# Out-projection Winograd quads rescheduled: three quads per half instead of two, activation sums built earlier, and the scratch and mT pools opened sooner

A Trainium2 kernel in Tile, reviewed for correctness before it was run.

## The reference

~~~python
import jax, jax.numpy as jnp
from jax import lax
import numpy as np
D_MODEL = 2048
BATCH = 1
SEQ = 256
DEPTH = 1
GRID_W = 64
GM_GROUPS = 8
GM_HEAD = 128
GM_WIDTH = GM_GROUPS * GM_HEAD
CHUNK = 128
NA_HEADS = 16
NA_HEAD_DIM = 64
NA_WIDTH = NA_HEADS * NA_HEAD_DIM
NA_KR = 8
NA_KC = 16
N_BRANCH = 2
IN_COLS = 2 * GM_WIDTH + 3 * NA_WIDTH + N_BRANCH * D_MODEL
D_FF = 5504
CONV_W = 3
RMS_EPS = 1e-6
LN_EPS = 1e-5
NEG_INF = -1e30
kernel_name = "hybrid_gmlp_natten_convffn_encoder"
def rms_norm(x, g):
    xf = x.astype(jnp.float32)
    y = xf * lax.rsqrt(jnp.mean(xf * xf, axis=-1, keepdims=True) + RMS_EPS)
    return (y * g.astype(jnp.float32)).astype(x.dtype)
def gmlp_branch(uv, ln_g, ln_b, w_s, b_s):
    b, t, _ = uv.shape
    uv = jax.nn.gelu(uv)
    u, v = jnp.split(uv, 2, axis=-1)
    vf = v.astype(jnp.float32)
    mu = jnp.mean(vf, axis=-1, keepdims=True)
    var = jnp.mean(jnp.square(vf - mu), axis=-1, keepdims=True)
    v = ((vf - mu) * lax.rsqrt(var + LN_EPS) * ln_g.astype(jnp.float32)
         + ln_b.astype(jnp.float32)).astype(u.dtype)
    v = v.reshape(b, t // CHUNK, CHUNK, GM_GROUPS, GM_HEAD)
    mixed = jnp.einsum('gpq,bnqgc->bnpgc', w_s, v) + b_s.T[None, None, :, :, None]
    return u * mixed.reshape(b, t, GM_WIDTH)
def neighbourhood_attn(q, k, v, rpb):
    b, t, _ = q.shape
    rows = t // GRID_W
    kr = min(NA_KR, rows)
    def to_grid(z):
        return z.reshape(b, rows, GRID_W, NA_HEADS, NA_HEAD_DIM).transpose(0, 3, 1, 2, 4)
    qg, kg, vg = to_grid(q), to_grid(k), to_grid(v)
    r = jnp.arange(rows)
    row_start = jnp.clip(r - kr // 2, 0, rows - kr)
    row_idx = row_start[:, None] + jnp.arange(kr)[None, :]
    k_blk = kg[:, :, row_idx]
    v_blk = vg[:, :, row_idx]
    c = jnp.arange(GRID_W)
    col_start = jnp.clip(c - NA_KC // 2, 0, GRID_W - NA_KC)
    in_win = (c[None, :] >= col_start[:, None]) & (c[None, :] < col_start[:, None] + NA_KC)
    dr_i = (row_idx - r[:, None]) + (NA_KR - 1)
    dc_i = jnp.clip(c[None, :] - c[:, None], -(NA_KC - 1), NA_KC - 1) + (NA_KC - 1)
    bias = rpb.astype(jnp.float32)[:, dr_i[:, None, :, None], dc_i[None, :, None, :]]
    bias = jnp.where(in_win[None, None, :, None, :], bias, NEG_INF)
    scale = NA_HEAD_DIM ** -0.5
    s = jnp.einsum('bhrcd,bhrikd->bhrcik', qg.astype(jnp.float32),
                   k_blk.astype(jnp.float32)) * scale + bias[None]
    p = jax.nn.softmax(s.reshape(b, NA_HEADS, rows, GRID_W, kr * GRID_W), axis=-1)
    p = p.reshape(b, NA_HEADS, rows, GRID_W, kr, GRID_W)
    o = jnp.einsum('bhrcik,bhrikd->bhrcd', p, v_blk.astype(jnp.float32))
    return o.transpose(0, 2, 3, 1, 4).reshape(b, t, NA_WIDTH).astype(q.dtype)
def mixer_block(x, g_norm, w_in, ln_g, ln_b, w_s, b_s, rpb, w_branch, w_out):
    h = rms_norm(x, g_norm)
    proj = h @ w_in
    uv, qkv, gates = jnp.split(proj, [2 * GM_WIDTH, 2 * GM_WIDTH + 3 * NA_WIDTH], axis=-1)
    q, k, v = jnp.split(qkv, 3, axis=-1)
    y_a = gmlp_branch(uv, ln_g, ln_b, w_s, b_s)
    y_b = neighbourhood_attn(q, k, v, rpb)
    g_a, g_b = jnp.split(jax.nn.sigmoid(gates), 2, axis=-1)
    merged = g_a * (y_a @ w_branch[:GM_WIDTH]) + g_b * (y_b @ w_branch[GM_WIDTH:])
    return x + merged @ w_out
def conv_ffn(x, g_norm, w_up, conv_k, conv_b, w_down):
    h = rms_norm(x, g_norm)
    up = h @ w_up
    t = up.shape[1]
    pad = jnp.pad(up, ((0, 0), (1, 1), (0, 0)))
    up = (pad[:, :t] * conv_k[0] + pad[:, 1:t + 1] * conv_k[1]
          + pad[:, 2:t + 2] * conv_k[2] + conv_b)
    gate, val = jnp.split(up, 2, axis=-1)
    return x + (jax.nn.silu(gate) * val) @ w_down
def setup_inputs(seed: int = 0) -> dict:
    key = jax.random.key(seed)
    ks = jax.random.split(key, 17)
    f32 = jnp.float32
    n = lambda k, s: jax.random.normal(k, s, f32)
    return {
        "x": n(ks[0], (BATCH, SEQ, D_MODEL)),
        "norm_mix": 1.0 + 0.1 * n(ks[1], (DEPTH, D_MODEL)),
        "w_in": n(ks[2], (DEPTH, D_MODEL, IN_COLS)) * D_MODEL ** -0.5,
        "gm_ln_g": 1.0 + 0.1 * n(ks[3], (DEPTH, GM_WIDTH)),
        "gm_ln_b": 0.01 * n(ks[4], (DEPTH, GM_WIDTH)),
        "gm_w_s": n(ks[5], (DEPTH, GM_GROUPS, CHUNK, CHUNK)) * CHUNK ** -0.5,
        "gm_b_s": 1.0 + 0.1 * n(ks[6], (DEPTH, GM_GROUPS, CHUNK)),
        "na_rpb": 0.5 * n(ks[7], (DEPTH, NA_HEADS, 2 * NA_KR - 1, 2 * NA_KC - 1)),
        "w_branch": n(ks[8], (DEPTH, GM_WIDTH + NA_WIDTH, D_MODEL)) * GM_WIDTH ** -0.5,
        "w_out": n(ks[9], (DEPTH, D_MODEL, D_MODEL)) * D_MODEL ** -0.5,
        "norm_ffn": 1.0 + 0.1 * n(ks[10], (DEPTH, D_MODEL)),
        "w_up": n(ks[11], (DEPTH, D_MODEL, 2 * D_FF)) * D_MODEL ** -0.5,
        "conv_k": n(ks[12], (DEPTH, CONV_W, 2 * D_FF)) * CONV_W ** -0.5,
        "conv_b": 0.01 * n(ks[13], (DEPTH, 2 * D_FF)),
        "w_down": n(ks[14], (DEPTH, D_FF, D_MODEL)) * D_FF ** -0.5,
        "norm_final": 1.0 + 0.1 * n(ks[15], (D_MODEL,)),
    }
def reference(x, norm_mix, w_in, gm_ln_g, gm_ln_b, gm_w_s, gm_b_s, na_rpb, w_branch, w_out,
              norm_ffn, w_up, conv_k, conv_b, w_down, norm_final):
    for l in range(DEPTH):
        x = mixer_block(x, norm_mix[l], w_in[l], gm_ln_g[l], gm_ln_b[l], gm_w_s[l], gm_b_s[l],
                        na_rpb[l], w_branch[l], w_out[l])
        x = conv_ffn(x, norm_ffn[l], w_up[l], conv_k[l], conv_b[l], w_down[l])
    return rms_norm(x, norm_final)
_drawn_inputs = setup_inputs
def setup_inputs(seed=0):
    import zlib
    import numpy as np
    out = dict(_drawn_inputs(seed))
    spreads = {}
    factors = {'gm_ln_b': 8.0, 'conv_b': 8.0}
    for name, (base, spread) in spreads.items():
        noise = np.random.default_rng([zlib.crc32(name.encode()), seed]).standard_normal(out[name].shape)
        drawn = base * np.exp(spread * noise) if base else spread * noise
        out[name] = __import__('jax').numpy.asarray(drawn.astype(out[name].dtype))
    for name, factor in factors.items():
        out[name] = (out[name] * factor).astype(out[name].dtype)
    return out
~~~

## The kernel before

This version passed the check below.

Parts that the change does not touch are left out, as marked.

~~~python
from contextlib import ExitStack
import concourse.bass as bass
import concourse.tile as tile
from concourse import mybir
from concourse._compat import with_exitstack
from concourse.masks import make_identity
F32 = mybir.dt.float32
F32R = mybir.dt.float32r
AF = mybir.ActivationFunctionType
OP = mybir.AluOpType
AX = mybir.AxisListType
PSUM = bass.MemoryType.PSUM
T = 256
D = 2048
NT = T // 128
KD = D // 128
GMW = 1024
GMG = 8
HEADS = 16
NAW = 1024
DFF = 5504
NF = DFF // 128
IN_COLS = 2 * GMW + 3 * NAW + 2 * D
U0, V0, Q0, K0, VA0, GA0, GB0 = 0, 1024, 2048, 3072, 4096, 5120, 7168
RPB_R, RPB_C = 15, 31
NEG = -1e30
ROWS = T // 64
NBLK = 4
WIN = 32
WIN0 = (0, 8, 24, 32)
UNION = 40
HPG = 4
RUN = (ROWS - 1) * RPB_C + WIN
RMS_EPS = 1e-6
LN_EPS = 1e-5
LOAD_AHEAD = 5
SPLIT_AHEAD = 3
WAKE = 17
V_QUADS, V_ORDER = ((5, 6), (0, 1, 6, 7, 8, 9, 10, 11, 12, 13, 2, 3, 4, 5, 14, 15))
VA_QUADS, VA_ORDER = ((2, 4, 6), (6, 7, 0, 1, 2, 3, 10, 11, 4, 5, 14, 15, 12, 13, 8, 9))
X_TURN = ((0, 0), (3, 1), (1, 2), (4, 2), (5, 3), (2, 4), (6, 6), (7, 9))
SPLIT_TO = (3, 4, 4, 7, 8, 8, 11, 12, 12)
STATS_AT, NORM_AT, LN_AT, LATE_AT, ATTN_AT = ((7, 8, 10, 11, 13, 14, 15, 16), 17, 31, 33, 2)
LOAD_ROWS, LOAD_WS, LOAD_LN, LOAD_LATE = ((8, 11, 14, 17), 30, (24, 26, 28), 20)
GELU_AT = (21, 18)
X_SUMS = ((1, 3, 4), (2, 6, 9), (6, 18, 19))
GATE_PAIRS = (2, 4, 6)
GATE_QUADS = ((2, 4, 6), (1, 3, 5))
GATE_ORDER = (tuple(range(16)), (0, 1, 4, 5, 2, 3, 8, 9, 6, 7, 12, 13, 10, 11, 14, 15))
OUT_PAIRS = (3, 5)
OUT_QUADS = ((3, 5), (1, 3))
OUT_ORDER = (tuple(range(16)), (0, 1, 6, 7, 2, 3, 10, 11, 4, 5, 8, 9, 12, 13, 14, 15))
TURN_X2 = (13, 1)
Y_GAP = 224
DOWN_PAIRS = (3, 5, 7, 9, 10, 12, 14, 16, 17, 19)
DOWN_QUADS = (DOWN_PAIRS, (2, 4, 6, 8, 9, 11, 13, 14, 16, 18))
@with_exitstack
def trunk_kernel(ctx, tc, x, x_t, vecs, w_in, ln_g, ln_b, w_st, b_s, rpb, w_branch, w_out, w_up, w_down,
                 norm_final, out):
    nc = tc.nc
    ctx.enter_context(tc.manual_schedule())
    def pool(name, side="left", bufs=1, space=None):
        kw = {} if space is None else {"space": space}
        st = ExitStack()
        p = st.enter_context(tc.tile_pool(name=name, bufs=bufs, side=side, reuse_waits="tile", **kw))
        return p, st
    def keep(name, side="left", bufs=1, space=None):
        p, st = pool(name, side, bufs, space)
        ctx.push(st)
        return p
    psum = keep("psum", bufs=8, space=PSUM)
    const = keep("const")
    wpool = keep("weights")
    tmp = keep("tmp")
    hpool = keep("hT")
    ypool, y_st = pool("yT", "right")
    junk = tmp.tile([128, 512], F32, name="junk")
    def bank():
        return psum.tile([128, 512], F32, name="bank")
    pieces = []
    def plan(src, row0, nk, blocks):
        first = len(pieces)
        for k in range(0, nk, 2):
            pieces.append((src, row0 + k * 128, min(2, nk - k), blocks, 128 * src.shape[-1]))
        return first
    def plan_wide(src, row0, order, c0):
        first = len(pieces)
        for k in order:
            pieces.append((src, row0 + k * 128, 2, (c0, 512, 1, 0), 512))
        return first
    raw, split_t = {}, {}
    whole, units = {}, {}
    n_loaded = [0]
    n_split = [0]
    def load_to(n):
        while n_loaded[0] < min(n, len(pieces)):
            i = n_loaded[0]
            n_loaded[0] += 1
            if i in preload:
                for f in preload[i]:
                    f()
            src, r0, kn, (c0, cn, nb, cs), step = pieces[i]
            w = wpool.tile([128, 2, 512], F32, name="wraw", bufs=LOAD_AHEAD)
            ld = src.shape[-1]
            if i == 0:
                for k in range(kn):
                    nc.sync.dma_start(w[:, k, :cn], src[r0:r0 + 128, c0 + k * step:c0 + k * step + cn])
            elif nb == 1:
                nc.sync.dma_start(
                    w[:, :kn, :cn],
                    bass.AP(tensor=src.tensor, offset=src.offset + r0 * ld + c0,
                            ap=[[ld, 128], [step, kn], [1, cn]]))
            else:
                for b in range(nb):
                    nc.sync.dma_start(
# ... lines 116 to 121 left out
    def split_to(n):
        while n_split[0] < min(n, len(pieces)):
# ... lines 124 to 127 left out
            h = wpool.tile([128, 2, 512], F32R, name="whi", bufs=SPLIT_AHEAD + 1)
            l = wpool.tile([128, 2, 512], F32R, name="wlo", bufs=SPLIT_AHEAD + 1)
# ... lines 130 to 138 left out
            elif i:
                part(slice(0, kn))
            else:
                part(slice(0, 1))
                x_split(1)
# ... lines 144 to 153 left out
    def begin(i):
        cur[0] = i
        load_to(i + LOAD_AHEAD)
        if i < len(SPLIT_TO):
            run_tasks(i)
            split_to(SPLIT_TO[i])
        else:
            split_to(i + SPLIT_AHEAD + 1)
            run_tasks(i)
# ... lines 163 to 188 left out
    def products(g, ps, i, b, h, l):
        kind, n0, nk, m, acts, done = g
        k0 = 2 * (i - n0)
        for kk in range(min(2, nk - k0)):
            k = k0 + kk
            a = acts(k)
            st, sp = k == 0, k == nk - 1
            p = ps[b][:, :m]
            xh = a[:, 0, b * 128:(b + 1) * 128]
            xl = a[:, 1, b * 128:(b + 1) * 128]
            nc.tensor.matmul(p, xh, h[:, kk, :m], start=st, stop=False)
            nc.tensor.matmul(p, xl, h[:, kk, :m], start=False, stop=False)
            nc.tensor.matmul(p, xh, l[:, kk, :m], start=False, stop=sp)
    lows = []
    def run_group(g, by_block=0):
        kind, n0, nk, m, acts, done = g
        nblk = NT if kind == "nat" else m // 128
        n1 = n0 + (nk + 1) // 2
        ps = None
# ... lines 208 to 220 left out
        for b in range(nblk):
# ... lines 222 to 225 left out
            done(ps, b)
    def wide(src, row0, order, c0, acts, quads, room, done, sums=None, odd=None, stored=None, split_room=None):
        n0 = plan_wide(src, row0, order, c0)
        boxes = {}
        for n, q in enumerate(quads):
            i = n0 + 2 * q
            own = odd if odd and n % 2 else split_room or room
            whole[i] = whole[i + 1] = None
            units[i], units[i + 1] = 1, 2
            b = boxes[q] = {}
            if stored:
                b["acts"] = {}
                at(i - 4, lambda b=b, k=order[2 * q]: stored(k // 2, b["acts"]))
            else:
                b["acts"] = sums[order[2 * q]]
            at(i - 3, lambda i=i, b=b: weight_sums(i, b, room))
            at(i - 2, lambda b=b, own=own: weight_sums_split(b, own))
        return ("wide", n0, order, acts, quads, boxes, done)
    def sum_acts_at(i, j, box, pair, room, name, early=False):
        at(i, lambda: act_sums(pair(), box, room, early))
        at(j, lambda: act_sums_split(box, room, name))
    def triple(p, x, h, l, st, sp):
        xh, xl = x
        nc.tensor.matmul(p, xh, h, start=st, stop=False)
        nc.tensor.matmul(p, xl, h, start=False, stop=False)
        nc.tensor.matmul(p, xh, l, start=False, stop=sp)
# ... lines 252 to 257 left out
    def act_sums(a, box, room, early):
        w = room("f", F32)
        f = w[:, 0].rearrange("p (k t) -> p k t", k=2)
        if early:
            for kk in range(2):
                nc.scalar.activation(f[:, kk], xr[:, 2 * a + kk], AF.Copy, scale=gmix[:, 2 * a + kk:2 * a + kk + 1])
        else:
            nc.vector.tensor_add(f, a[:, :, 0, :].bitcast(F32), a[:, :, 1, :].bitcast(F32))
        act_blocks(w[:, 1], *(f[:, k, t * 128:(t + 1) * 128] for k in range(2) for t in range(2)))
# ... lines 267 to 292 left out
    def run_wide(g, tail=0):
        kind, n0, order, acts, quads, boxes, done = g
        n1 = n0 + len(order)
        P = C = None
# ... lines 297 to 302 left out
        for i in range(n0, n1 - tail):
            begin(i)
            q, r = divmod(i - n0, 2)
            if C is None:
                c = [bank() for _ in range(4)]
                C = [c[:2], c[2:]]
            if q not in quads:
                for t, c in ((0, 0), (0, 1), (1, 0), (1, 1)) if i > 1 else ((0, 0), (1, 0), (0, 1), (1, 1)):
                    plain(i, t, c)
                split_t.pop(i)
                continue
            st, sp = q == quads[0], q == quads[-1]
            k, k1 = order[2 * q:2 * q + 2]
            if r == 0:
                if st:
                    P = [bank() for _ in range(4)]
                (h0, l0), (h1, l1) = split_t[i], split_t[i + 1]
                triple(P[0], x_of(k, 0), h0[:, 0], l0[:, 0], st, sp)
                triple(C[0][0], x_of(k1, 0), h1[:, 0], l1[:, 0], False, False)
                triple(C[0][1], boxes[q]["acts"]["s"][3], h1[:, 1], l1[:, 1], False, False)
# ... lines 323 to 325 left out
            S, W = boxes[q]["acts"]["s"], boxes[q]["t"]
            triple(P[1], S[1], *W[1], st, sp)
            triple(P[3], S[0], *W[3], st, sp)
            triple(P[2], S[2], *W[2], st, sp)
            triple(C[1][0], x_of(k1, 1), *W[4], False, False)
            if sp:
# ... lines 332 to 347 left out
    ident = const.tile([128, 128], F32)
    make_identity(nc, ident)
    xin, xin_st = pool("xin")
    xs = xin.tile([128, NT, D], F32)
    xr = xin.tile([128, KD, T], F32, name="xr")
# ... lines 353 to 357 left out
    gmix = const.tile([128, KD], F32)
    gffn = const.tile([128, KD], F32)
    ck = const.tile([128, 4, 2 * NF], F32)
# ... lines 361 to 367 left out
    one = const.tile([128, 1], F32)
# ... lines 369 to 377 left out
    def rstd(name, ssum, n, eps):
        w = ssum.shape[-1]
        a = const.tile([128, w], F32, name=name + "_a")
        r = const.tile([128, w], F32, name=name + "_r")
        s = const.tile([128, w], F32, name=name + "_s")
# ... lines 383 to 390 left out
    def bcast_cols(r):
        rb = const.tile([128, T], F32, name="rb")
# ... lines 393 to 398 left out
    def split_pair(p, dsts, gs):
        for kk in range(2):
            nc.scalar.activation(dsts[kk][:, 0, :], p[:, kk * T:(kk + 1) * T], AF.Copy,
                                 scale=1.0 if gs is None else gs[:, kk:kk + 1])
        for kk in range(2):
            hi, lo, v = dsts[kk][:, 0, :].bitcast(F32), dsts[kk][:, 1, :], p[:, kk * T:(kk + 1) * T]
            if gs is None:
                nc.vector.tensor_sub(lo, v, hi)
            else:
                nc.vector.scalar_tensor_tensor(lo, v, gs[:, kk:kk + 1], hi, op0=OP.mult, op1=OP.subtract)
    def split_plain(p, dst):
        nc.scalar.activation(dst[:, 0, :], p, AF.Copy)
        nc.vector.tensor_sub(dst[:, 1, :], p, dst[:, 0, :].bitcast(F32))
    def new_pair(p, name):
        t = p.tile([128, 2, 2, T], F32R, name=name)
# ... lines 414 to 426 left out
    yT = []
    first_rooms = ("t13", "t24", "h13", "h24", "l13", "l24", "s0", "s1", "s2")
    def first_room(name, dt):
        return ypool.tile([128, 2, 512], dt, name=f"y{first_rooms.index('t13' if name == 'f' else name)}")
    def open_y():
        for k in range(KD // 2):
            yT.extend(new_pair(ypool, f"y{k}"))
        ypool.tile([128, Y_GAP // 4], F32, name="gap")
# ... lines 435 to 445 left out
    def add_sums(ps, x):
        for t in range(NT):
            for c in range(2):
                (nc.vector.tensor_sub if c else nc.vector.tensor_add)(x[t][c], ps[t][c], x[t][c])
    def ev_v_sums(P, i):
        def go():
            v = gm_pool["v"] = [gm_pool["p"].tile([128, GMW], F32, name=f"vg{t}") for t in range(NT)]
# ... lines 453 to 455 left out
    def ev_v(ps, i):
        add_sums(ps, gm_pool["v4"])
        su = gm_pool["sum"] = const.tile([128, NT], F32, name="vsum")
# ... lines 459 to 464 left out
    def ln_stats():
        i = cur[0]
        nm = const.tile([128, NT], F32, name="nmu")
        s2 = const.tile([128, NT], F32, name="vs2")
        s4 = const.tile([128, NT, 2], F32, name="vs4")
        nr = const.tile([128, NT], F32, name="nmr")
# ... lines 471 to 494 left out
    def ev_u(j):
        def done(ps, i):
            G = gm_pool["p"]
            if j == 0:
                gm_pool["u"] = [G.tile([128, T], F32, name=f"u{b}") for b in range(8)]
# ... lines 500 to 509 left out
    def combine(ps):
        outs = []
        bs = []
        for p in ps:
            t = tmp.tile([128, T], F32, name="tb", bufs=3)
            nc.scalar.activation(t, p[:, T:], AF.Copy)
            a = tmp.tile([128, T], F32, name="ta", bufs=6)
# ... lines 517 to 519 left out
    def mix(g):
# ... lines 521 to 524 left out
        y = gm_pool["p"].tile([128, T], F32, name="ya", bufs=1)
# ... lines 526 to 555 left out
    def ev_qk(j):
        def done(ps, i):
            a = combine(ps)
            rows_of = (slice(0, 64), slice(64, 128))
            def spread(b):
                A = at_pool["p"]
                q, k, hp = a[b], a[2 + b], 2 * j + b
                KL = at_pool["kl"]
                nc.vector.tensor_mul(q, q, st1["rb"])
                nc.vector.tensor_mul(k, k, st1["rb"])
                Q, K = [], []
                for s in range(2):
                    own, oth = rows_of[s], rows_of[1 - s]
                    qs = A.tile([128, T], F32R, name=f"qs{s}")
                    ks = A.tile([128, T], F32R, name=f"ks{s}")
# ... lines 571 to 582 left out
    def bias_start(i, g):
        A = at_pool["p"]
        runs = []
        def load(b, r):
            t, half = divmod(b, 2)
            if b % 2 == 0 and r == 0:
                runs.append(A.tile([128, HPG, 128], F32, name=f"run{t}"))
# ... lines 590 to 594 left out
        def keep_window(b):
# ... lines 596 to 599 left out
            high = {0: 22, NBLK - 1: 38}.get(b, 30)
            sides = [(1, -4 * low, 0, 16 if b == NBLK - 1 else WIN), (-1, 4 * high + 3, 16 if b == 0 else 0, WIN)]
            if b == NBLK - 1:
                sides = sides[::-1]
            def select(dst, src, n, side):
                sign, base, k0, k1 = side
                nc.gpsimd.affine_select(out=dst[:, :, k0:k1], in_=src[:, :, k0:k1] if src is dst else src,
                                        pattern=[[0, n], [4 * sign, k1 - k0]], compare_op=OP.is_ge, fill=NEG,
                                        base=base + 4 * sign * k0, channel_multiplier=sign)
# ... lines 609 to 615 left out
        def mask(t):
            if t == 0:
                at_pool["bias", g] = A.tile([128, NT, HPG, 128], F32, name="bias")
# ... lines 619 to 624 left out
    def attend(hp, i):
        A = at_pool["p"]
        box = {}
        def scores():
            Q, K, KL = at_pool.pop(("qk", hp))
# ... lines 630 to 637 left out
            sc = A.tile([128, 2, NT, 128], F32, name="sc", bufs=2)
# ... lines 639 to 647 left out
            mx = const.tile([128, 2, NT], F32, name="mx", bufs=2)
            sm = const.tile([128, 2, NT], F32, name="sm", bufs=2)
# ... lines 650 to 665 left out
        def turn():
            sc = box["p"]
            pT = A.tile([128, 2, NT, 128], F32, name="pT", bufs=1)
# ... lines 669 to 678 left out
            for b in range(NBLK):
                for s in range(2):
                    h, q = 2 * hp + s, (b % 2) * 64
                    nc.tensor.matmul(pp[s * 64:(s + 1) * 64, b * 64:(b + 1) * 64],
                                     at_pool["v"][:, b, h * 64:(h + 1) * 64], pT[:, s, b // 2, q:q + 64],
                                     start=True, stop=True, skip_group_check=True)
            at_pool["done"] = at_pool.get("done", 0) + 1
            y = yT[GMG + hp]
            nc.scalar.activation(in_blocks(y[:, 0, :]), packed(pp[:, :T]), AF.Copy)
            nc.vector.tensor_sub(in_blocks(y[:, 1, :]), packed(pp[:, :T]), in_blocks(y[:, 0, :]).bitcast(F32))
        at(i, scores)
        at(i + 1, soft)
        at(i + 2, weigh)
        at(i + 5, turn)
        at(i + 8, apply)
    mg = {}
    def gate_tile(br):
        mg["t", br] = mg["p"].tile([128, NT, 1024], F32, name=f"g{br}")
    def ev_gate(br, j):
        def done(ps, i):
            if j == 0:
                gate_tile(br)
            g = mg[br, j] = mg["t", br][:, :, j * 512:(j + 1) * 512]
            for t in range(NT):
                nc.scalar.activation(g[:, t, :], ps[t], AF.Sigmoid, scale=st1["r"][:, t:t + 1])
        return done
    def ev_gate_sums(br):
        def done(P, i):
            def go():
                gate_tile(br)
                mg["x", br] = [[mg["t", br][:, t, c * 512:(c + 1) * 512] for c in range(2)] for t in range(NT)]
                post_sums(P, mg["x", br], junk)
            at(i + 1, go)
        return done
    def ev_gate_wide(br):
        def done(ps, i):
            g = mg["t", br]
            add_sums(ps, mg["x", br])
            def sigmoid():
                for t in range(NT):
                    nc.scalar.activation(g[:, t, :], g[:, t, :], AF.Sigmoid, scale=st1["r"][:, t:t + 1])
            at(i + 1, sigmoid)
            for c in range(2):
                mg[br, 2 + c] = g[:, :, c * 512:(c + 1) * 512]
        return done
    def ev_branch(br, j):
        def done(ps, i):
            g = mg[br, j]
            for t in range(NT):
                nc.vector.tensor_mul(g[:, t, :], ps[t], g[:, t, :])
            if br == 1:
                for t in range(NT):
                    nc.vector.tensor_add(g[:, t, :], g[:, t, :], mg[0, j][:, t, :])
                at(i + 2, lambda: turn_m(j))
        return done
    def open_m(half):
        p, mg["m_st", half] = pool(f"mT{half}")
        for c in range(half * 4, half * 4 + 4):
            mg["mT"] += new_pair(p, f"m{c}")
            mg["pairs"].append(pair_of[p, f"m{c}"])
    mg["mT"], mg["pairs"] = [], []
    def turn_m(j):
        if j == 2:
            open_m(1)
        g = mg[1, j]
        for k2 in range(2):
            p = bank()
            for kk in range(2):
                c = k2 * 2 + kk
                for t in range(NT):
                    nc.tensor.transpose(p[:, kk * T + t * 128:kk * T + (t + 1) * 128],
                                        g[:, t, c * 128:(c + 1) * 128], ident)
            k = j * 4 + k2 * 2
            split_pair(p, mg["mT"][k:k + 2], None)
    rs = {}
    def ev_sums(j, room):
        def done(P, i):
            x2 = rs["x2"]
            p1, p5, p6, p7 = P
            x11, x12, x21, x22 = (x2[:, t, c * 512:(c + 1) * 512] for t in range(2) for c in (j, j + 1))
            m = {}
            def first_half():
                ab, cd = room("t13", F32), room("t24", F32)
                m["v"], m["u3"], m["w"] = cd[:, 0], cd[:, 1], ab[:, 0]
                nc.scalar.activation(ab[:, 0], p1, AF.Copy)
                nc.vector.tensor_add(x11, p1, x11)
                nc.vector.tensor_sub(ab[:, 1], ab[:, 0], p6)
                nc.vector.tensor_add(m["v"], p5, ab[:, 1])
                nc.vector.tensor_add(m["u3"], p7, ab[:, 1])
                nc.vector.tensor_add(m["w"], p5, m["u3"])
            def second_half():
                nc.vector.tensor_sub(x12, x12, m["v"])
                nc.vector.tensor_add(x21, x21, m["u3"])
                nc.vector.tensor_sub(x22, x22, m["w"])
            at(i + 1, first_half)
            at(i + 2, second_half)
        return done
    def load_residual(j):
        nc.gpsimd.dma_start(rs["x2"][:, :, j * 512:(j + 1) * 512],
                            bass.AP(tensor=x.tensor, offset=x.offset + j * 512,
                                    ap=[[D, 128], [128 * D, NT], [1, 512]]))
    def ev_out(g):
        def done(ps, i):
            x2 = rs["x2"]
            for t in range(NT):
                for c in range(2):
                    v = x2[:, t, (2 * g + c) * 512:(2 * g + c + 1) * 512]
                    nc.vector.tensor_add(v, ps[t][c], v)
            def squares(j):
                for t in range(NT):
                    nc.scalar.activation(junk, x2[:, t, j * 512:(j + 1) * 512], AF.Square,
                                         accum_out=rs["ss"][:, t, j:j + 1])
            for c in range(2):
                at(i + TURN_X2[g] + c, lambda j=2 * g + c: turn_x2(j))
                at(i + 3 + c, lambda j=2 * g + c: squares(j))
            if g == 1:
                at(i + 5, norm2)
        return done
    def norm2():
        s = const.tile([128, NT], F32, name="ss2")
        nc.vector.tensor_reduce(s, rs["ss"], axis=AX.X, op=OP.add)
        r = rstd("n2", s, D, RMS_EPS)
        at(cur[0] + 3, lambda: rs.__setitem__("rb", bcast_cols(r)))
    def turn_x2(j):
        x2 = rs["x2"]
        for k2 in range(2):
# ... lines 805 to 814 left out
    def ev_up(f0, nb):
        def done(ps, i):
# ... lines 817 to 819 left out
            for p in ps:
                t = tmp.tile([128, T], F32, name="tb", bufs=3)
                nc.scalar.activation(t, p[:, T:], AF.Copy)
                u = tmp.tile([128, T], F32, name="ta", bufs=6)
                nc.vector.tensor_add(u, p[:, :T], t)
                a.append(u)
            def conv(b):
                c = []
                for u, ch in ((a[b], f0 + b), (a[n + b], NF + f0 + b)):
                    nc.vector.tensor_mul(u, u, rs["rb"])
                    v = ff["p"].tile([128, T], F32, name="tc", bufs=4)
# ... lines 831 to 838 left out
            def gate(b, g, v):
# ... lines 840 to 843 left out
                if b and f0 // 2 in ff["kept"]:
                    at(cur[0] + 2, sums)
                    at(cur[0] + 3, sums_split)
            def sums():
                own["w"] = ff["more"].tile([128, 512], F32, name="sw")
                act_blocks(own["w"], *(own[k][:, t * 128:(t + 1) * 128] for k in range(2) for t in range(2)))
            def sums_split():
                o = ff["more"].tile([128, 2, 512], F32R, name="so")
# ... lines 852 to 854 left out
            if n > 1:
                at(i + (5 if f0 + 3 == NF else 3), lambda: conv(1))
        return done
    fin = {}
# ... lines 859 to 882 left out
    def finish_start():
        fin["part"] = const.tile([128, NT], F32, name="part")
        nc.vector.tensor_reduce(fin["part"], fin["ss"][:, :, 0:2], axis=AX.X, op=OP.add)
        nc.vector.tensor_scalar(fin["part"], fin["part"], 1.0 / D, RMS_EPS, op0=OP.mult, op1=OP.add)
    def finish(ps, t, c):
# ... lines 888 to 890 left out
        if c == 0:
            fin["y", t] = hpool.tile([128, 2, 512], F32, name=f"h{t}")
# ... lines 893 to 897 left out
            return
        a, r, q, e, pt, both = (const.tile([128, 1], F32, name=f"{n}3{t}") for n in "arqepb")
        nc.vector.tensor_scalar(pt, fin["ss"][:, t, 2:3], 1.0 / D, fin["part"][:, t:t + 1], op0=OP.mult, op1=OP.add)
        nc.vector.tensor_scalar(a, fin["ss"][:, t, 3:4], 1.0 / D, pt, op0=OP.mult, op1=OP.add)
        nc.scalar.activation(q, a, AF.Sqrt)
        nc.vector.reciprocal(r, q)
        nc.vector.scalar_tensor_tensor(e, r, r, a, op0=OP.mult, op1=OP.mult)
        nc.vector.tensor_scalar(e, e, -0.5, 1.5, op0=OP.mult, op1=OP.add)
        def write():
            on_act = (3,) if t else (1, 3)
            cuts = (0, 256, 768, 1024, 1536, 2048)
            for n in (0, 1, 2, 3, 4):
                v = x2[:, t, cuts[n]:cuts[n + 1]]
                u = y[:, n - 3] if n > 2 else v
                if n in on_act:
                    nc.scalar.activation(v, u, AF.Copy, scale=both)
                else:
                    nc.vector.tensor_scalar(v, u, r, e, op0=OP.mult, op1=OP.mult)
                if n == 0:
                    nc.vector.tensor_mul(both, r, e)
            for n in (0, 1, 2, 3, 4):
                (nc.scalar if n == 3 else nc.sync).dma_start(out[0, t * 128:(t + 1) * 128, cuts[n]:cuts[n + 1]],
                                                             x2[:, t, cuts[n]:cuts[n + 1]])
        if t:
            write()
        else:
            fin["out"] = write
    w_in2 = w_in[0]
    w_br, w_o, w_u, w_d = w_branch[0], w_out[0], w_up[0], w_down[0]
    xt = lambda k: xT[k]
    s_room = {}
    def sums_room(name, dt):
        return s_room["p"].tile([128, 2, 512], dt, name=name)
    def odd_room(name, dt):
        return s_room["odd"].tile([128, 2, 512], dt, name=name)
    first_sums = {2 * q: {} for q, _, _ in X_SUMS}
    g_v = wide(w_in2, 0, V_ORDER, V0, xt, V_QUADS, first_room, (ev_v_sums, ev_v), first_sums,
               odd_room)
    g_va = wide(w_in2, 0, VA_ORDER, VA0, xt, VA_QUADS, first_room, (ev_va_sums, ev_va), first_sums)
    for n, (q, i, j) in enumerate(X_SUMS):
        sum_acts_at(i, j, first_sums[2 * q], lambda q=q: q,
                    lambda name, dt, i=i: first_room("s2" if name == "f" and i < 9 else name, dt), f"s{n}", True)
    g_u = [stationary(w_in2, 0, KD, U0 + j * 512, 512, 1, 0, xt, ev_u(j)) for j in range(2)]
    def g_qk(j):
        return stationary(w_in2, 0, KD, Q0 + j * 256, 256, 2, K0 - Q0, xt, ev_qk(j))
    def g_gate(br, j):
        return natural(w_in2, 0, KD, (GA0, GB0)[br] + j * 512, 512, xt, ev_gate(br, j))
    def g_branch(br, j):
        return natural(w_br, br * 1024, 8, j * 512, 512, lambda k: yT[br * 8 + k], ev_branch(br, j))
    g_at = [g_qk(0), g_gate(0, 0), g_qk(1), g_gate(1, 0), g_qk(2), g_gate(0, 1), g_qk(3), g_gate(1, 1),
            g_branch(0, 0), g_branch(0, 1)]
    g_m = [g_branch(1, 0), g_branch(1, 1)]
    x_sums, m_sums = ({2 * q: {} for q in qs} for qs in (GATE_PAIRS, OUT_PAIRS))
    g_gw = [wide(w_in2, 0, GATE_ORDER[br], (GA0, GB0)[br] + 1024, xt, GATE_QUADS[br], sums_room,
                 (ev_gate_sums(br), ev_gate_wide(br)), x_sums) for br in range(2)]
    g_m2 = [g_branch(br, j) for j in (2, 3) for br in range(2)]
    g_o = [wide(w_o, 0, OUT_ORDER[g], g * 1024, lambda k: mg["mT"][k], OUT_QUADS[g], sums_room,
                (ev_sums(2 * g, sums_room), ev_out(g)), m_sums) for g in range(2)]
    for n, q in enumerate(GATE_PAIRS):
        i = g_gw[0][1] - 3 + 3 * n
        sum_acts_at(i, i + 1, x_sums[2 * q], lambda q=q: x_pairs[q], sums_room, f"s{n}")
    for n, q in enumerate(OUT_PAIRS):
        i = g_o[0][1] + 3 + 3 * n
        sum_acts_at(i, i + 1, m_sums[2 * q], lambda q=q: mg["pairs"][q], sums_room, f"s{n}")
    g_up = []
    for f in range(0, NF, 2):
        nb = min(2, NF - f)
        g_up.append(stationary(w_u, 0, KD, f * 128, nb * 128, 2, DFF, lambda k: rs["h", k], ev_up(f, nb)))
    h_room = {n: f"h{i}" for i, n in enumerate(("t13", "t24", "h13", "h24", "l13", "l24", "s0", "s1"))}
    def down_room(name, dt):
        return hpool.tile([128, 2, 512], dt, name=h_room[name])
    def both_rooms(name, dt):
        n = ff[name] = ff.get(name, -1) + 1
        return (ff["twice"] if n % 2 else hpool).tile([128, 2, 512], dt, name=h_room[name])
    def stored(pair, box):
        n = ff["turn"] = ff.get("turn", -1) + 1
        o = down_room(f"s{n % 2}", F32R)
        nc.gpsimd.dma_start(o.bitcast(F32), ff["kept"][pair])
        box["s"] = sums_of(o)
    def down_order(g):
        free = [p for p in range(NF // 2) if p not in DOWN_PAIRS]
        kept = list(DOWN_PAIRS)
        pairs = [(kept if q in DOWN_QUADS[g] else free).pop(0) for q in range(NF // 2)]
        return tuple(2 * p + kk for p in pairs for kk in range(2)) + (NF - 1,)
    g_dn = [wide(w_d, 0, down_order(g), g * 1024, lambda k: ff["a"][k], DOWN_QUADS[g], down_room,
                 (ev_sums(2 * g, down_room), ev_down if g == 0 else finish), stored=stored, split_room=both_rooms) for g in range(2)]
    dram = keep("dram", space=bass.MemoryType.DRAM)
    ff["kept"] = {p: dram.tile([128, 2, 512], F32, name=f"sums{p}") for p in DOWN_PAIRS}
    preload[0] = [lambda: load_xt(0, 1)]
    for n, (c, _) in enumerate(X_TURN[1:]):
        preload[n + 2] = [lambda c=c: load_xt(2 * c, 2)]
    for n, i in enumerate(LOAD_ROWS):
        preload.setdefault(i, []).append(lambda n=n: load_x(512 * n, 512))
    at(0, lambda: x_split(0))
    at(0, lambda: split_to(1))
    for c, i in X_TURN[1:]:
        at(i, lambda c=c: x_chunk(c))
    xsq = const.tile([128, NT, 4], F32)
    def x_stats(c, t):
        nc.scalar.activation(junk, xs[:, t, c * 512:(c + 1) * 512], AF.Square, accum_out=xsq[:, t, c:c + 1])
    def x_norm():
        s = const.tile([128, NT], F32, name="ss1")
        nc.vector.tensor_reduce(s, xsq, axis=AX.X, op=OP.add)
        r = rstd("n1", s, D, RMS_EPS)
        st1["r"] = r
    for n, i in enumerate(STATS_AT):
        at(i, lambda n=n: x_stats(*divmod(n, 2)))
    at(NORM_AT, x_norm)
    at(LATE_AT, lambda: st1.__setitem__("rb", bcast_cols(st1["r"])))
    G, G_st = pool("gmlp", "right")
    gm_pool["p"] = G
    gm_pool["wsT"] = G.tile([128, GMG, 128], F32, name="wsT")
    gm_pool["g"] = G.tile([128, GMW], F32, name="lng")
    gm_pool["b"] = G.tile([128, GMW], F32, name="lnb")
    gm_pool["bs"] = G.tile([128, GMG, 128], F32, name="bsb")
    preload[LOAD_WS] = [load_ws]
    for n, (dst, src) in enumerate(((gm_pool["g"], ln_g), (gm_pool["b"], ln_b),
                                    (gm_pool["bs"].rearrange("p a b -> p (a b)"), b_s))):
        preload[LOAD_LN[n]] = [lambda dst=dst, src=src: nc.sync.dma_start(
            dst, bass.AP(tensor=src.tensor, offset=src.offset, ap=[[0, 128], [1, GMW]]))]
    preload.setdefault(LOAD_LATE, []).append(load_late)
    def open_attn():
        xin_st.close()
        A, at_pool["st"] = pool("attn")
        at_pool["p"] = A
        at_pool["kl"] = [A.tile([128, T], F32R, name=f"kl{s}") for s in range(2)]
        for s in range(2):
            nc.gpsimd.memset(at_pool["kl"][s][(1 - s) * 64:(2 - s) * 64].bitcast(F32), 0.0)
        at_pool["v"] = A.tile([128, NBLK, NAW], F32, name="vw")
        bias_start(g_u[1][1] + 2, 0)
    at(g_u[0][1] + ATTN_AT, open_attn)
    s_room["odd"], odd_st = pool("odd")
    at(g_v[1] + 15, odd_st.close)
    run_wide(g_v)
    run_wide(g_va)
    for g in g_u:
        run_group(g)
    run_group(g_at[0])
    G_st.close()
    mg["p"], mg_st = pool("merge", "right")
    for g in g_at[1:]:
        run_group(g)
    run_group(g_m[0])
    assert at_pool["done"] == HEADS // 2
    at_pool["st"].close()
    open_m(0)
    s_room["p"], s_st = pool("sums")
    for g in g_m[1:]:
        run_group(g)
    for g in g_gw:
        run_wide(g)
    s_st.close()
    for g in g_m2:
        run_group(g)
    rs["ss"] = const.tile([128, NT, 4], F32, name="ss_2")
    def open_x2():
        mg_st.close()
        y_st.close()
        xp, xp_st = pool("x2", "right")
        ctx.push(xp_st)
        rs["x2"] = xp.tile([128, NT, D], F32, name="x2")
        s_room["p"], s_room["st"] = pool("sums")
        for j in range(4):
            load_residual(j)
    at(g_o[0][1] + 2, open_x2)
    for g in g_o:
        run_wide(g)
    s_room["st"].close()
    for half in (1, 0):
        mg["m_st", half].close()
    fa, fa_st = pool("act")
    ctx.push(fa_st)
    ff["ap"] = [fa.tile([128, min(2, NF - k), 2, T], F32R, name=f"a{k // 2}") for k in range(0, NF, 2)]
    ff["a"] = [ff["ap"][k // 2][:, k % 2] for k in range(NF)]
    ff["more"], more_st = pool("more")
    fc = {}
    def open_conv():
        ff["p"], fc["st"] = pool("conv", "right")
    at(g_up[0][1] + 3, open_conv)
    for g in g_up:
        run_group(g)
    def open_twice():
        more_st.close()
        ff["twice"], twice_st = pool("twice")
        ctx.push(twice_st)
    at(g_dn[0][1] + 3, open_twice)
    def open_fin():
        fc["st"].close()
        fin["p"], fin_st = pool("fin", "right")
        ctx.push(fin_st)
        for _ in range(2):
            load_fin()
    fin["ss"] = const.tile([128, NT, 4], F32, name="ss_3")
    at(g_dn[0][1] + 6, open_fin)
    def load_fin():
        j = fin["next"] = fin.get("next", -1) + 1
        fin["g", j] = fin["p"].tile([128, 512], F32, name="gfin", bufs=2)
        nc.gpsimd.dma_start(fin["g", j], bass.AP(tensor=norm_final.tensor, offset=norm_final.offset + j * 512,
                                                 ap=[[0, 128], [1, 512]]))
    fin["load"] = load_fin
    at(g_dn[1][1] + 20, sqrt_ready)
    at(g_dn[1][1] + 24, finish_start)
    run_wide(g_dn[0])
    run_wide(g_dn[1], SPLIT_AHEAD + 1)
    finish_tasks()
_INS = ['x', 'x_t', 'vecs', 'w_in', 'gm_ln_g', 'gm_ln_b', 'w_st', 'gm_b_s', 'na_rpb', 'w_branch', 'w_out', 'w_up',
        'w_down', 'norm_final']
_OUTS = [((1, 256, 2048), 'float32')]
def kernel(**inputs):
    import numpy as _np
    import concourse.bacc as _bacc
    import concourse.tile as _tile
    from concourse import mybir as _mybir
    from concourse.bass_utils import run_bass_kernel_spmd as _run
    nc = _bacc.Bacc("TRN2", target_bir_lowering=False, num_devices=1, dynamic_dma_scratch_size=2048)
    arrays, args = {}, []
    def columns(name):
        return _np.asarray(inputs[name]).reshape(-1, 128).T
    laid = dict(inputs)
    laid["x_t"] = _np.asarray(inputs["x"])[0].T.reshape(KD, 128, T).transpose(1, 0, 2)
    laid["vecs"] = _np.concatenate([columns(n) for n in ("norm_mix", "norm_ffn", "conv_k", "conv_b")], axis=1)
    laid["w_st"] = _np.asarray(inputs["gm_w_s"])[0].transpose(2, 0, 1)
    for name in _INS:
        a = _np.ascontiguousarray(laid[name])
        arrays[f"in_{name}_dram"] = a
        args.append(nc.dram_tensor(f"in_{name}_dram", a.shape, _mybir.dt.from_np(a.dtype), kind="ExternalInput").ap())
    for i, (shape, dtype) in enumerate(_OUTS):
        dt = _mybir.dt.from_np(_np.dtype(dtype))
        args.append(nc.dram_tensor(f"out_{i}_dram", shape, dt, kind="ExternalOutput").ap())
    with _tile.TileContext(nc) as tc:
        trunk_kernel(tc, *args)
    r = _run(nc, [arrays], core_ids=[0])
    got = tuple(r.results[0][f"out_{i}_dram"] for i in range(len(_OUTS)))
    return got[0]
~~~

## The change

The change saves TensorE work in the output projection. Each half of `w_o` now runs three seven-product quads instead of two, all built on activation pairs 0, 1 and 2. Those pairs are ready long before the projection begins, so their sums are formed during the last branch products, and the first half can open with a quad. To allow this, the `sums` pool and the second `mT` pool open before `g_m2`, and the float scratch for the activation sums shares the `l24` room to save 4 KiB per partition.

~~~diff
--- before.py
+++ after.py
@@ -46,11 +46,11 @@
 X_SUMS = ((1, 3, 4), (2, 6, 9), (6, 18, 19))
 GATE_PAIRS = (2, 4, 6)
 GATE_QUADS = ((2, 4, 6), (1, 3, 5))
 GATE_ORDER = (tuple(range(16)), (0, 1, 4, 5, 2, 3, 8, 9, 6, 7, 12, 13, 10, 11, 14, 15))
-OUT_PAIRS = (3, 5)
-OUT_QUADS = ((3, 5), (1, 3))
-OUT_ORDER = (tuple(range(16)), (0, 1, 6, 7, 2, 3, 10, 11, 4, 5, 8, 9, 12, 13, 14, 15))
+OUT_PAIRS = (0, 1, 2)
+OUT_QUADS = ((0, 2, 4), (1, 3, 5))
+OUT_ORDER = ((0, 1, 6, 7, 2, 3, 8, 9, 4, 5, 10, 11, 12, 13, 14, 15), (6, 7, 0, 1, 8, 9, 2, 3, 10, 11, 4, 5, 12, 13, 14, 15))
 TURN_X2 = (13, 1)
 Y_GAP = 224
 DOWN_PAIRS = (3, 5, 7, 9, 10, 12, 14, 16, 17, 19)
 DOWN_QUADS = (DOWN_PAIRS, (2, 4, 6, 8, 9, 11, 13, 14, 16, 18))
@@ -737,10 +737,8 @@
             mg["mT"] += new_pair(p, f"m{c}")
             mg["pairs"].append(pair_of[p, f"m{c}"])
     mg["mT"], mg["pairs"] = [], []
     def turn_m(j):
-        if j == 2:
-            open_m(1)
         g = mg[1, j]
         for k2 in range(2):
             p = bank()
             for kk in range(2):
@@ -956,10 +954,11 @@
     for n, q in enumerate(GATE_PAIRS):
         i = g_gw[0][1] - 3 + 3 * n
         sum_acts_at(i, i + 1, x_sums[2 * q], lambda q=q: x_pairs[q], sums_room, f"s{n}")
     for n, q in enumerate(OUT_PAIRS):
-        i = g_o[0][1] + 3 + 3 * n
-        sum_acts_at(i, i + 1, m_sums[2 * q], lambda q=q: mg["pairs"][q], sums_room, f"s{n}")
+        i = g_m2[0][1] + 2 + 3 * n
+        sum_acts_at(i, i + 1, m_sums[2 * q], lambda q=q: mg["pairs"][q],
+                    lambda name, dt: sums_room("l24" if name == "f" else name, dt), f"s{n}")
     g_up = []
     for f in range(0, NF, 2):
         nb = min(2, NF - f)
         g_up.append(stationary(w_u, 0, KD, f * 128, nb * 128, 2, DFF, lambda k: rs["h", k], ev_up(f, nb)))
@@ -1046,8 +1045,10 @@
         run_group(g)
     for g in g_gw:
         run_wide(g)
     s_st.close()
+    open_m(1)
+    s_room["p"], s_room["st"] = pool("sums")
     for g in g_m2:
         run_group(g)
     rs["ss"] = const.tile([128, NT, 4], F32, name="ss_2")
     def open_x2():
@@ -1055,9 +1056,8 @@
         y_st.close()
         xp, xp_st = pool("x2", "right")
         ctx.push(xp_st)
         rs["x2"] = xp.tile([128, NT, D], F32, name="x2")
-        s_room["p"], s_room["st"] = pool("sums")
         for j in range(4):
             load_residual(j)
     at(g_o[0][1] + 2, open_x2)
     for g in g_o:
~~~

## The check

The check is the build for the chip, then a run in the instruction-level simulator with its race detector on. The run must end, and the outputs must be finite and agree with the reference within bounds. The ways it can end:

A. it passes
B. a data race: two accesses to the same memory (SBUF, PSUM or DRAM) that nothing orders, a PSUM bank conflict among them
C. a semaphore race: a wait that different increments can meet, or an increment or clear that is not ordered with a wait and can change what the wait sees
D. deadlock or hang: instructions wait on each other for ever, whether the build finds the cycle, the simulator stops, or the run times out
E. NaN or inf turns up in an output or on the way
F. wrong values: finite, but they differ from the reference by more than the check allows
G. a read of memory that was never written or still holds another tile's data, or an access out of bounds
H. the build refuses the kernel: no space, an operand or instruction that the hardware rules do not allow, or a check of the builder such as low-precision accumulation
I. the chip stops the program with an error

## The review, before the run

Let M be the first piece of `g_m2`. Its four branch groups take 4 pieces each, so `g_o[0]` starts at n0 = M+16 and `g_o[1]` at n1 = n0+16.

**Order and keys: safe.** Quads (0,2,4) of the first order start at k = 0, 2, 4. Quads (1,3,5) of the second order start there too. These match the `m_sums` keys 0, 2, 4, and each order is a permutation of 0..15.

**Activation sums: safe.** They run at M+2, M+5 and M+8, each with its split one piece later. Pairs 0 to 2 come from `turn_m(0)` and `turn_m(1)`, both finished by the third piece of `g_gw[0]`. `l24` is next needed by `weight_sums_split` at n0-2 = M+14, so sharing it is fine.

**Pools: safe.** The left stack is mT0, mT1, sums, and it closes in reverse. `merge` closes at n0+2, after `turn_m(3)`, which is registered first for the same piece.

**Space: fits by estimate.** Beyond const and tmp, the new peak is weights 52, hT 32, mT 32, sums 9×4 = 36, merge 16 and yT about 36.2, or 204.2 KiB. The unchanged down phase holds 52+32+86+16+16+4 = 206 KiB.

**Scratch reuse: safe.** In `g_o[0]`, weight sums fall at n0-3, n0+1 and n0+5, and `first_half` takes t13/t24 at n0+10. In `g_o[1]`, they fall at n1-1, n1+3 and n1+7, with `first_half` at n1+12.

**PSUM at the start of `g_o[0]`: tight but feasible.** Slots are given at first write. Piece n0 writes P[0], C[0][0] and C[0][1]. P[1], P[3], P[2] and C[1][0] follow at n0+1, then `turn_m(3)` takes two transient banks at n0+2. The ninth write waits only for the `turn_m` evictions, which come earlier in the code.

**PSUM in `g_o[1]`: not closed.** C takes four banks at n1 and P takes one at n1+2 and three at n1+3, so all eight are held.
- The last quad moved from 3 to 5, so `sp` falls at n1+11. `at(i + 1, first_half)` then lands at n1+12, where it was n1+8 before. P is read there and cannot be released sooner.
- `TURN_X2 = (13, 1)` is unchanged. If `done` receives the last piece n0+15, `turn_x2(0)` also lands on n1+12.
- `turn_x2(0)` was registered a whole group earlier, so with tasks run in registration order it is emitted before `first_half`.
- Its transposes need a ninth bank. Its ScalarE and VectorE evictions wait for those transposes, and `first_half`, which would free P, sits behind them on the same engines.
- Under `manual_schedule()` that is a cycle over slots, found at build. The old quads left four pieces of margin.

**Accumulation start in `g_o[0]`: also wrong.** No earlier group had quad 0 in its quads.
- The quad path hard-codes `triple(C[0][0], x_of(k1, 0), h1[:, 0], l1[:, 0], False, False)`, and likewise for C[0][1] and C[1][0].
- Until now a `plain` call at quad 0 opened all four C banks, presumably with a start on the first piece. Now the first write to C[0][0] carries no start.
- The Trainium skill's PSUM page says a matmul without the first flag adds wherever the written bit is set, and earlier bank users left those bits set. Stale products would be added to the result. C[1][1], first written by `plain` at n0+2, very probably has no start either.
- If the build gets through, this gives wrong finite values, or a refusal over another tile's bytes.

**Races and semaphores.** Tile generates all of them, and the change adds no manual synchronisation.

The place deserving least trust is the bank budget at n1+12, followed closely by the missing start at quad 0. The build is met first, so the slot cycle should show before any value is computed. The main doubts are whether the manual order is strict and whether tasks run in registration order.

A 3%, B 2%, C 1%, D 46%, E 3%, F 22%, G 14%, H 8%, I 1%

Forecast: D

## The result

The version read memory that it had not written, or went out of bounds.

~~~text
RuntimeError: Attempt to read data for psum tensor bank_5164 (id: 129) accessed memory that's potentially conflicting with
  - bank_4882 (line 79, id: 122)
~~~

## The repair

A later version passed the same check. Against the failing version:

~~~diff
--- before.py
+++ after.py
@@ -42,20 +42,20 @@
 SPLIT_TO = (3, 4, 4, 7, 8, 8, 11, 12, 12)
 STATS_AT, NORM_AT, LN_AT, LATE_AT, ATTN_AT = ((7, 8, 10, 11, 13, 14, 15, 16), 17, 31, 33, 2)
 LOAD_ROWS, LOAD_WS, LOAD_LN, LOAD_LATE = ((8, 11, 14, 17), 30, (24, 26, 28), 20)
 GELU_AT = (21, 18)
 X_SUMS = ((1, 3, 4), (2, 6, 9), (6, 18, 19))
 GATE_PAIRS = (2, 4, 6)
 GATE_QUADS = ((2, 4, 6), (1, 3, 5))
 GATE_ORDER = (tuple(range(16)), (0, 1, 4, 5, 2, 3, 8, 9, 6, 7, 12, 13, 10, 11, 14, 15))
 OUT_PAIRS = (0, 1, 2)
-OUT_QUADS = ((0, 2, 4), (1, 3, 5))
-OUT_ORDER = ((0, 1, 6, 7, 2, 3, 8, 9, 4, 5, 10, 11, 12, 13, 14, 15), (6, 7, 0, 1, 8, 9, 2, 3, 10, 11, 4, 5, 12, 13, 14, 15))
+OUT_QUADS = ((1, 3, 5), (1, 3, 5))
+OUT_ORDER = ((6, 7, 0, 1, 8, 9, 2, 3, 10, 11, 4, 5, 12, 13, 14, 15),) * 2
 TURN_X2 = (13, 1)
 Y_GAP = 224
 DOWN_PAIRS = (3, 5, 7, 9, 10, 12, 14, 16, 17, 19)
 DOWN_QUADS = (DOWN_PAIRS, (2, 4, 6, 8, 9, 11, 13, 14, 16, 18))
 @with_exitstack
 def trunk_kernel(ctx, tc, x, x_t, vecs, w_in, ln_g, ln_b, w_st, b_s, rpb, w_branch, w_out, w_up, w_down,
                  norm_final, out):
     nc = tc.nc
     ctx.enter_context(tc.manual_schedule())
~~~

## Why

The fault is quad 0 in the first half of the output projection: `OUT_QUADS = ((0, 2, 4), (1, 3, 5))`. A wide group has two sets of banks. `P` holds the products of the quads. `C` holds the running sums, and `plain` pieces also write to it.

In `run_wide`, `P` is opened with `st`, which is true when `q == quads[0]`. The printed quad writes to `C` get no such flag. The quad path writes `triple(C[0][0], x_of(k1, 0), h1[:, 0], l1[:, 0], False, False)`, and does the same for `C[0][1]` and `C[1][0]`. `triple` passes its fifth argument as `start=st`, so these matmuls never carry a start flag. The code relies on an earlier `plain` piece having opened the four `C` banks.

That held for every earlier plan. The first quads are 5 for `V_QUADS`, 2 for `VA_QUADS`, 2 and 1 for `GATE_QUADS`, 3 and 1 for the old `OUT_QUADS`, and 3 and 2 for `DOWN_QUADS`. With quad 0 listed, the first piece of `g_o[0]` skips the `if q not in quads` branch. It takes four fresh tiles for `C` and at once issues matmuls without a start into two of them, `C[0][0]` and `C[0][1]`.

The pool has `bufs=8`, so by then each `bank` tile takes over a slot that an earlier `bank` tile used. A matmul without a start adds to the slot wherever its written bits are set, which means reading it. What it reads still belongs to the earlier tile. The message fits this: a read of `bank_5164` meets the data of `bank_4882`, both named `bank`. Which of the `C` banks tripped it first is not shown.

The repair makes the first half `(1, 3, 5)`. Pieces n0 and n0+1 then fall in quad 0 and go through `plain` for all four `(t, c)`, so every `C` bank is opened before the first quad touches it. This cures the fault: the first write no longer accumulates onto stale data.

The new `OUT_ORDER` adds no start, but the quad change needs it. Under the failing order, `order[2 * q]` for q = 1 is 6, while `m_sums` has keys 0, 2 and 4. The repaired order gives 0, 2, 4 at q = 1, 3, 5. Three quads per half are kept, but neither half opens with one.

`OUT_PAIRS`, the earlier activation sums, the `l24` sharing and the moved pools are unchanged by the repair. A version that keeps them passes, so none of them is the fault on its own.

The body of `plain` and the rest of the quad path are left out, so its start flag is inferred from the versions that pass. Whether `C[1][1]` also lacked a start is not settled. Another repair would be to give each of the four `C` banks a start on its own first write in the group, whichever path and piece issues it; not run.

## On a chip

It would do harm: the Trainium skill's PSUM page says a matmul without the first flag adds wherever an earlier matmul left the written bit set, and raises no error. Stale bank contents would be added to the first half of the output projection, giving wrong values. This rests on that page and the code; no chip run is shown.

## The review in hindsight

The review named the cause under "Accumulation start in `g_o[0]`: also wrong", quoted the right `triple` line, and even allowed for "a refusal over another tile's bytes". It then forecast D, and put F above G for this fault.

The step that went wrong is "Under `manual_schedule()` that is a cycle over slots, found at build." Among other things it needed `done` to receive the last piece n0+15 and tasks to run in registration order, neither of which the printed code settles. The review listed the task order among its main doubts, yet let this chain outrank a fault readable from two literal `False` arguments and a quad list starting at 0.

The repair keeps the second half's quads, order and `TURN_X2`, and passes, so the claimed cycle at n1+12 does not exist there. Which of its assumptions failed is not shown.

Between F and G, the first matmul without a start into a reused slot has to read an earlier tile's bytes wherever the written bits are set. A simulator that checks whose bytes a read touches stops there, before any output can be compared.

## What to carry to other kernels

When a schedule table changes which step comes first, check every accumulator for who issues the opening write with the start flag. A path with a hard-coded `start=False` relies on something earlier having prepared its banks, here the `plain` pieces. Compare the new table with all the old ones and look for a value none of them had, such as index 0. On trn2 a missing start adds stale PSUM data wherever the written bits are set, and the chip raises no error, so look for it by reading the code, with a checker, or by comparing values.
